# A change to a kernel

A Trainium2 kernel in raw Bass. Each change is traced through the code before it is run; then its result is given, and at the end why.

## The inputs

From the reference program:

~~~python
D_MODEL = 1024
BATCH = 1
SEQ = 512
DEPTH = 1
CTX_LEN = 256
GRID_W = 64
W_R = 1280
H_R = 5
BW = W_R // H_R
LRU_C = 8.0
CONV_R = 4
CONV_R_LEFT = 2
W_G = 1024
H_G = 8
GC = W_G // H_G
CHUNK = 128
D_FF = 2816
N_MOD = 6
EPS = 1e-6
OFF_RX = 0
OFF_RG = OFF_RX + W_R
OFF_U = OFF_RG + W_R
OFF_V = OFF_U + W_G
OFF_GR = OFF_V + W_G
OFF_GG = OFF_GR + D_MODEL
N_IN = OFF_GG + D_MODEL
_first_inputs = first_inputs
_narrow_inputs = first_inputs
CHUNK_2 = 64
SSM_WIDTH = 512
SSM_GROUP = 16
SSM_GROUPS = SSM_WIDTH // SSM_GROUP
SSM_STATE = 64
DT_MIN = 1e-3
DT_MAX = 1e-1
ATT_HEADS = 8
HEAD_DIM = 128
ATT_WIDTH = ATT_HEADS * HEAD_DIM
Q_BLOCK = 128
N_BRANCHES = 2
IN_SPLITS = (
    SSM_WIDTH,
    SSM_WIDTH + ATT_WIDTH,
    SSM_WIDTH + 2 * ATT_WIDTH,
    SSM_WIDTH + 3 * ATT_WIDTH,
    SSM_WIDTH + 3 * ATT_WIDTH + ATT_HEADS,
    SSM_WIDTH + 3 * ATT_WIDTH + ATT_HEADS + D_MODEL,
)
IN_COLS = SSM_WIDTH + 3 * ATT_WIDTH + ATT_HEADS + N_BRANCHES * D_MODEL
def setup_inputs(seed=0):
    out = dict(first_inputs(seed))
    for name, value in second_inputs(seed + 1).items():
        if name != "x":
            out[name + "_2"] = value
    return out
def setup_inputs(seed=0):
    import zlib
    import numpy as np
    out = dict(_drawn_inputs(seed))
    spreads = {}
    factors = {'mix_norm_g_2': 8.0,
     'ssm_a_re_2': 64.0,
     'ssm_a_im_2': 64.0,
     'ssm_log_step_2': 64.0,
     'ssm_b_re_2': 64.0,
     'ssm_b_im_2': 64.0,
     'ssm_c_re_2': 64.0,
     'ssm_c_im_2': 64.0,
     'fox_forget_bias_2': 4.307,
     'q_norm_g_2': 8.0,
     'k_norm_g_2': 8.0,
     'ffn_norm_g_2': 8.0,
     'peer_w_query_2': 3.311,
     'peer_sub_keys_2': 3.299,
     'peer_u_2': 3.655,
     'peer_v_2': 3.305}
    for name, (base, spread) in spreads.items():
        noise = np.random.default_rng([zlib.crc32(name.encode()), seed]).standard_normal(out[name].shape)
        drawn = base * np.exp(spread * noise) if base else spread * noise
        out[name] = __import__('jax').numpy.asarray(drawn.astype(out[name].dtype))
    for name, factor in factors.items():
        out[name] = (out[name] * factor).astype(out[name].dtype)
    return out
~~~

## The kernel

This version passes the check below. Parts that the changes do not touch are left out, as marked.

~~~python
import math
from contextlib import ExitStack
import numpy as np
import concourse.bass as bass
from concourse import mybir
F32 = mybir.dt.float32
F32R = mybir.dt.float32r
U32 = mybir.dt.uint32
ACT = mybir.ActivationFunctionType
ALU = mybir.AluOpType
AX = mybir.AxisListType.X
P = 128
T, TC = 512, 256
TX = T + TC
D = 1024
KD = D // P
# ... lines 17 to 21 left out
D_FF = 2816
NF = D_FF // P
# ... lines 24 to 26 left out
EPS = 1e-6
SSM = 512
KS = SSM // P
NS = 16
HEADS = 8
PH, PK, TOPK = 8, 128, 16
R = 5
RH = 3
NBK = 4
SLOT = 11 * P
NB = T // P
# ... lines 38 to 40 left out
SW = 2 * T + 2 * P
# ... lines 42 to 50 left out
for _n, _w in VECS:
    VCOL[_n] = _at
    _at += _w
NVEC = _at
# ... lines 55 to 66 left out
for _n in range(2 * NR):
# ... lines 68 to 77 left out
for _u in range(KD):
    stage(f"gr{_u}", ["BT"], True, lambda k, u=_u: ("gr_tanh", u + 1))
    stage(f"map{2 * _u}", ["BT"], False, lambda k, c=2 * _u: ("bt_ready", c + 1))
    stage(f"pr{_u}", ["T", "BT"], True, lambda k, u=_u: ("pr_mul", u + 1))
    stage(f"gg{_u}", ["BT"], True, lambda k, u=_u: ("gg_tanh", u + 1))
    stage(f"map{2 * _u + 1}", ["BT"], False, lambda k, c=2 * _u + 1: ("bt_ready", c + 1))
# ... lines 84 to 92 stand in the diff
        FFN += [f"down{_n // NFH}_{_u}" for _u in range(KD)]
for _name in FFN:
    if _name[0] == "g":
        stage(_name, ["BT"], True, lambda k, n=int(_name[1:]): ("ffpad_ready", n + 1))
# ... lines 97 to 105 left out
def projection(name, bank="B"):
# ... lines 107 to 109 left out
    else:
        sem = {"q": "q_ready", "k": "k_ready", "gs": "gs_tanh", "ga": "ga_tanh"}[name[:-1]]
        stage(name, [bank + "T"], True, lambda k: (sem, n + 1))
# ... lines 113 to 152 left out
TILE, BLOCK, USED, DONE, READ, FREED, HALF, WHOLE_OF, LOW = {}, {}, [], [], [], [], [], [], []
# ... lines 154 to 156 left out
    TILE[_name], BLOCK[_name], HIGH[_name] = len(USED), len(DONE), len(HIGH_DONE)
# ... lines 158 to 180 left out
def wait(eng, sem, value):
    if value > 0:
        eng.wait_ge(sem, value)
def chain(eng, sem, base=0):
    done = [0]
    def link(ins):
        done[0] += 1
        ins.then_inc(sem, 1)
        eng.wait_ge(sem, base + done[0])
        return ins
# ... lines 191 to 193 left out
    def link(ins):
        done[0] += 1
        ins.then_inc(sem, 1)
        wait(eng, sem, base + done[0] - count + 1)
        return ins
    return link
def build(nc, io):
    with ExitStack() as ctx:
        sems = {}
        def S(name):
            if name not in sems:
                sems[name] = ctx.enter_context(nc.semaphore(name))
            return sems[name]
        def sb(name, cols, dt=F32):
            return ctx.enter_context(nc.sbuf_tensor(name, [P, cols], dt))
        ring_t = sb("ring", R * D)
        wh_t, wl_t = sb("wh", RH * D, F32R), sb("wl", RH * D, F32R)
        vec, mod_t, small = sb("vec", NVEC), sb("mod", 96), sb("small", 1024)
# ... lines 212 to 215 left out
        B = 12288
        def ar(name, at, chunks, w=T, dt=F32):
# ... lines 218 to 220 left out
        psum = ctx.enter_context(nc.psum_tensor("psum", [P, 8, T], F32))
# ... lines 222 to 226 left out
        def C(name, n):
            return V(name)[:, n:n + 1]
        taken = [0]
        def sm(w, dt=F32):
            a = small[:, taken[0]:taken[0] + w]
            taken[0] += w
            assert taken[0] <= 1024
            return a
        def t3(a, w):
            return a.rearrange("p (c w) -> p c w", w=w)
        def both(name, at, chunks, w=T):
            return ar(name + "_hi", at, chunks, w, F32R), ar(name + "_lo", at + chunks * w, chunks, w, F32R)
        mod = mod_t[:, :].rearrange("p (n k) -> p n k", k=2)
# ... lines 240 to 242 left out
        nrm = [[ar(f"n{j}_{k}", at + k * w, 1, w)[:, 0, :] for k in range(6)]
# ... lines 244 to 262 left out
        bw, bt = ar("bw", B + 25600, 2, 2 * P), ar("bt", B + 26112, 2, 2 * P)
        bt1, bt2 = (ar(f"bt{k}", B + 26624 + P * k, 1, P)[:, 0, :] for k in range(2))
        u2, st = ar("u2", B, KS), ar("st", B + 2048, 4)
        qT, gaT = ar("qT", B + 4096, HEADS), ar("gaT", B + 8192, KD)
        ysh, ysl = both("ys", B + 12288, KS)
        mg2, turned = ar("mg2", B + 16384, KD), ar("turned", B + 17408, 4)
        outw, statew = ar("outw", B + 19456, 3, 2 * P), ar("statew", B + 20480, 3, SW)
        ysk, ht = ar("ysk", B + 24320, 1)[:, 0, :], ar("ht", B + 24832, 4)
# ... lines 271 to 295 left out
        a1, a2, gm = t3(sm(2 * KD), 2), sm(KD), sm(KD)
        hm2 = sm(KD)
        sp = [sm(2 * NR) for _ in range(6)]
        sp2, sp4n, hba, hbx = (sm(2 * NR) for _ in range(4))
        vss, vsd, vrs = sm(NB), sm(NB), sm(NB)
        sc = [sm(NS) for _ in range(12)]
        s_step, s_mag, s_cos, s_sin = (sm(NS) for _ in range(4))
        cr, ci = sm(NS), sm(NS)
        pw = sm(10 * 2 * NS).rearrange("p (l k s) -> p l k s", k=2, s=NS)
# ... lines 305 to 310 stand in the diff
            return slot(t, k * w, w)
        def whl(e, k, w=P):
            at = e % RH * D + k * w
            return wh_t[:, at:at + w], wl_t[:, at:at + w]
        sizes = {**{f"map{n}": (2 * P,) for n in range(NS)}, **{f"pr{n}": (5 * P, 5 * P) for n in range(KD)},
                 **{f"down{k}_{n}": (6 * P, 5 * P) for k in range(2) for n in range(KD)}}
        size = [n for name, signals, _, _ in STAGES
                for n in sizes.get(name, (D,) * sum("T" in s for s in signals))]
        def bank(b, n=T):
            return psum[:, b % NBK, 0:n]
# ... lines 321 to 328 left out
        def tile_here(eng, t):
            eng.wait_ge(S(f"tile_loaded{t % R}"), t // R * 16 + 16)
        def block_free(eng, b):
            if b >= NBK:
                name, count = READ[b - NBK]
                eng.wait_ge(S(name), count)
        def block_here(eng, b):
            eng.wait_ge(S("pe_done"), DONE[b])
        def tile_used(eng, t):
            eng.wait_ge(S("pe_done"), USED[t])
        def halves_here(eng, e):
            eng.wait_ge(S(LOW[e][0]), LOW[e][1])
        block = ctx.enter_context(nc.Block())
        @block.sync
        def _(sp):
# ... lines 344 to 423 left out
            def expert_out_tile(v):
                m, half = v // 2, v % 2
# ... lines 426 to 456 left out
        def _(pe):
            PE = S("pe_done")
            def mm(out, lhsT, rhs, first, last, **kw):
                return nc.tensor.matmul(out, lhsT, rhs, start=first, stop=last, **kw)
            def three(out, halves, act, c, first, last):
                (wh, wl), (xh, xl) = halves, act
                mm(out, wh, xh[:, c, :], first, False)
                mm(out, wh, xl[:, c, :], False, False)
                return mm(out, wl, xh[:, c, :], False, last)
            def project(name, act, ready=None, at=0, parts=(KD,), high=False):
                k, kc = 0, sum(parts)
                if high:
                    upper_free(pe, HIGH[name])
                    out = upper(HIGH[name])
                else:
                    block_free(pe, BLOCK[name])
                    out = bank(BLOCK[name])
                for i, chunks in enumerate(parts):
                    e = HALF[TILE[name] + i]
                    halves_here(pe, e)
                    for kk in range(chunks):
                        if ready:
                            pe.wait_ge(S(ready), at + k + 1)
# ... lines 480 to 485 stand in the diff
                for j, bk in enumerate(banks):
                    n = first + c * len(banks) + j
                    pe.wait_ge(S("sq_ready"), n + 1)
                    mm(psum[:, bk, :], ones[:, :], nrm[k][n % 2], c == 0, c == KD - 1).then_inc(S("sq_used"), 1)
            def summed(stage, k, first, banks, roots, **kw):
                for n in range(KD + 2):
                    if n < KD:
                        ready = {**kw, "ready": kw["ready"] if n == 0 else None}
# ... lines 494 to 496 left out
            def modulation(name, n):
# ... lines 498 to 501 left out
                last.then_inc(PE, 1)
            pe.wait_ge(S("consts_ready"), 4)
            for c in range(KD):
# ... lines 505 to 507 left out
                mm(psum[:, 5, :], ones[:, :], sq[:, 0:T], c == 0, c == KD - 1).then_inc(S("sq_used"), 1)
# ... lines 509 to 511 left out
            pe.wait_ge(S("norm_done"), KD)
# ... lines 513 to 540 left out
            def token_major(stage, read):
                for half in range(2):
                    if half:
                        pe.wait_ge(S(read), NB)
                    for kg in range(4):
# ... lines 546 to 555 left out
                        last.then_inc(PE, 1)
# ... lines 557 to 562 left out
            for hd in range(HG):
# ... lines 564 to 568 left out
                last.then_inc(PE, 1)
            def input_map(c):
                b = BLOCK[f"map{c}"]
                block_free(pe, b)
                pe.wait_ge(S("bw_ready"), c + 1)
                for k in range(2):
                    last = nc.tensor.transpose(bank(b)[:, k * P:(k + 1) * P], bw[:, c % 2, k * P:(k + 1) * P],
                                               ident[:, :])
                last.then_inc(PE, 1)
            for n in range(KD):
                project(f"gr{n}", h)
                input_map(2 * n)
                project(f"pr{n}", yr, ready="yr_ready" if n == 0 else None, parts=(5, 5))
                project(f"gg{n}", h)
# ... lines 583 to 589 stand in the diff
                    project(name, ffs, ready="ff_ready" if name == "down0_0" else None, parts=(6, 5))
# ... lines 591 to 599 stand in the diff
                wait(pe, S("xs_read"), 4 * c)
                for k in range(2):
                    last = mm(psum[:, 5 + k, :], statew[:, c % 3, 2 * T + k * P:2 * T + (k + 1) * P], u2[:, c // 4, :],
                              True, True)
# ... lines 604 to 613 stand in the diff
                b = BLOCK[f"hs{n}"]
                block_free(pe, b)
                pe.wait_ge(S("hsq_ready"), n + 1)
                mm(bank(b), ones[:, :], ht[:, n % 2, :], True, True).then_inc(PE, 1)
# ... lines 618 to 627 left out
            for name in AFTER:
# ... lines 629 to 631 left out
                if name == "glu0":
                    pe.wait_ge(S("ysg_ready"), KS)
                e = HALF[TILE[name]]
                halves_here(pe, e)
                for j in range(2):
# ... lines 637 to 640 left out
                    last.then_inc(PE, 1)
# ... lines 642 to 650 left out
            last.then_inc(PE, 1)
# ... lines 652 to 654 left out
            def scores(hd):
                pe.wait_ge(S("qk_normed"), HEADS + hd + 1)
                for qb in range(NB):
# ... lines 658 to 661 left out
                    mm(bank(b)[:, qb * P:nk], ident[:, :], maskt[:, :], False, True).then_inc(PE, 1)
# ... lines 663 to 666 left out
            for hd in range(HEADS):
                project(IN_HEADS[hd], h, high=True)
                pe.wait_ge(S("p_ready"), NB * (hd + 1))
                for kb in range(NB):
# ... lines 671 to 675 left out
                    last.then_inc(PE, 1)
# ... lines 677 to 681 left out
                upper_free(pe, b)
                for kb in range(NB):
                    pe.wait_ge(S("pt_ready"), NB * hd + kb + 1)
# ... lines 685 to 692 stand in the diff
                b = BLOCK[f"keys{n}"] if n < KEYS_FIRST else BLOCK[f"ui{n - KEYS_FIRST}"]
                block_free(pe, b)
                for tb in range(NB):
                    last = mm(bank(b)[:, tb * P:(tb + 1) * P], pq[:, n, tb * P:(tb + 1) * P],
                              keys_w[:, n // 8, n % 8 * P:(n % 8 + 1) * P], True, True)
                last.then_inc(PE, 1)
            def turn_picks(tb):
                pe.wait_ge(S("picks_ready"), tb + 1)
                wait(pe, S("picksT_ready"), tb)
# ... lines 702 to 705 left out
            def spread(n):
# ... lines 707 to 712 left out
                last.then_inc(PE, 1)
            def expert_in(j):
# ... lines 715 to 720 left out
                last.then_inc(PE, 1)
            def expert_out(v):
                m, half = v // 2, v % 2
# ... lines 724 to 748 left out
        def _(act):
# ... lines 750 to 830 left out
            for n in range(HG):
# ... lines 832 to 840 left out
                if n == NB:
                    act.wait_ge(S("v_sq"), NB)
                    A(vsd, vss, ACT.Sqrt, scale=1.0 / W_G, bias=epsc).then_inc(S("v_sd"), 1)
            high_after(TILE["mix"])
            act.wait_ge(S("yr_ready"), NR)
            def input_map(c):
                b = BLOCK[f"map{c}"]
                if c >= 2:
                    act.wait_ge(S(f"bt_parked{c % 2}"), 16 * (c // 2))
                block_here(act, b)
                A(bt[:, c % 2, :], bank(b, 2 * P), ACT.Copy).then_inc(S("bt_ready"), 1)
                act.wait_ge(S("bt_ready"), c + 1)
                act.dma_start(states_d[c][:, 2 * T:SW], bt[:, c % 2, :]).then_inc(S(f"bt_parked{c % 2}"), 16)
            for n in range(KD):
                for j, name in enumerate(("gr", "gg")):
                    b = BLOCK[f"{name}{n}"]
                    block_here(act, b)
                    wait(act, S("merged"), n - 1)
                    A(mt[:, 2 * (n % 2) + j, :], bank(b), ACT.Tanh, scale=0.5).then_inc(S(f"{name}_tanh"), 1)
# ... lines 860 to 868 left out
            def squares(k, src, first, ready):
                for c in range(KD):
                    act.wait_ge(S(ready), c + 1)
                    wait(act, S("sq_used"), first + c - 1)
                    A(nrm[k][c % 2], src[:, c, :], ACT.Square).then_inc(S("sq_ready"), 1)
            def root(k, used):
                act.wait_ge(S("sq_used"), used)
                A(nrm[k][2], psum[:, 5, :], ACT.Sqrt, scale=1.0 / D, bias=epsc).then_inc(S("sd_done"), 1)
# ... lines 877 to 885 stand in the diff
                high_after(TILE[f"out{n}"])
                act.wait_ge(S("x_mixed"), n + 1)
                wait(act, S("sq_used"), KD + n - 1)
                A(nrm[1][n % 2], x[:, n, :], ACT.Square).then_inc(S("sq_ready"), 1)
            root(1, 2 * KD)
            highs_of_h(1, None)
            act.wait_ge(S("ffpads_zero"), 2)
            def gelu(n):
                act.wait_ge(S("ffconv"), 9 * (n + 1))
                wait(act, S("ff_used"), n - 1)
                A(fge[:, n % 2, :], fcv[:, n % 2, :], ACT.Gelu_apprx_tanh).then_inc(S("ff_gelu"), 1)
            def park_table(k):
                act.wait_ge(S("table_ready"), k + 1)
                act.dma_start(states_d[4 * k:4 * k + 4, :, 0:2 * T].rearrange("c p w -> p c w"), trig[k % 2])\
                    .then_inc(S(f"tables_parked{k % 2}"), 16)
            for name in FFN:
                n, t = int(name.split("_")[-1].strip("gl")), TILE[name]
                if name[0] == "g":
                    b = BLOCK[name]
                    wait(act, S("ffconv"), 9 * (n - 1))
# ... lines 906 to 913 left out
                elif name[0] == "l":
                    high_after(t)
                    if n + 1 < NF:
                        gelu(n + 1)
                    if n == NFH:
                        tile_used(act, TILE[f"down0_{KD - 1}"] + 1)
                    act.wait_ge(S("ff_used"), n + 1)
                    A(ffs[0][:, n % NFH, :], fra[:, n % 2, :], ACT.Copy).then_inc(S("ff_high"), 1)
# ... lines 922 to 929 stand in the diff
                            k = 2 * KD + 2 * n + j
# ... lines 931 to 940 stand in the diff
                block_here(act, b)
                A(dst[:, n, :], bank(b), ACT.Copy).then_inc(S(sem), 1)
                high_after(TILE[f"{name}{n}"])
            for n in range(KS):
                copy_out("u2_", u2, "u2_ready", n)
            def head_root(n):
                b = BLOCK[f"hs{n}"]
                block_here(act, b)
                wait(act, S("qk_normed"), n - 1)
                A(ht[:, 2 + n % 2, :], bank(b), ACT.Sqrt, scale=1.0 / P, bias=epsc).then_inc(S("hsd_done"), 1)
            def to_head(name, n, upper_bank=False):
                dst, hd = (qT, kT)[n // HEADS], n % HEADS
                if upper_bank:
                    upper_here(act, HIGH[name])
                    A(dst[:, hd, :], upper(HIGH[name]), ACT.Copy).then_inc(S(f"{name[0]}_ready"), 1)
                else:
                    block_here(act, BLOCK[name])
                    A(dst[:, hd, :], bank(BLOCK[name]), ACT.Copy).then_inc(S(f"{name[0]}_ready"), 1)
                high_after(TILE[name])
# ... lines 960 to 965 stand in the diff
                if upper_bank:
                    upper_here(act, HIGH[name])
                    A(dst[:, n, :], upper(HIGH[name]), ACT.Tanh, scale=0.5).then_inc(S("ga_tanh"), 1)
                else:
# ... lines 970 to 976 stand in the diff
                if c % 4 == 1 and c > 1:
                    act.wait_ge(S("ys_read"), c // 4)
                    A(ysk, ysk, ACT.Gelu_apprx_tanh).then_inc(S("ys_gelu"), 1)
# ... lines 980 to 983 left out
            act.wait_ge(S("ys_read"), KS)
            A(ysk, ysk, ACT.Gelu_apprx_tanh).then_inc(S("ys_gelu"), 1)
            act.wait_ge(S("out_done"), NS)
            for name in AFTER:
                n = int(name[-1])
                if name[:3] == "glu":
                    block_here(act, BLOCK[name] + 1)
                    wait(act, S("glu_mul"), n - 1)
                    A(gl[:, n % 2, :], bank(BLOCK[name] + 1), ACT.Tanh, scale=0.5).then_inc(S("glu_tanh"), 1)
# ... lines 993 to 999 left out
            A(fl[1], fl[2], ACT.Exp, scale=-1.0).then_inc(S("f_act"), 1)
# ... lines 1001 to 1004 left out
            for half in range(2):
# ... lines 1006 to 1008 left out
                for tb in range(NB):
                    A(vt2[:, tb, half * 512:(half + 1) * 512], psum[:, 4 + tb, :], ACT.Copy).then_inc(S("v2_read"), 1)
            def exponentials(hd):
                for qb in range(NB):
                    at, b = NB * (hd % 2) + qb, BLOCK[f"scores{hd}"] + qb
# ... lines 1014 to 1016 left out
                    A(probs[qb], bank(b, (qb + 1) * P), ACT.Exp,
                      bias=nmx[:, at:at + 1], accum_out=rs[:, at:at + 1]).then_inc(S("p_exp"), 1)
# ... lines 1019 to 1086 left out
        def _(ve):
            v = nc.vector
            link = chain(ve, S("dve_step"))
            TT, TS, STT = v.tensor_tensor, v.tensor_scalar, v.scalar_tensor_tensor
            next_low = [0]
            def low(e):
# ... lines 1093 to 1095 left out
                TT(wl, slot(t, 0, size[t]), wh.bitcast(F32), ALU.subtract).then_inc(S("low_by_ve"), 1)
# ... lines 1097 to 1104 left out
            def split(step, dst, n, src):
                hi, lo = dst[0][:, n, :], dst[1][:, n, :]
                step(v.tensor_copy(hi, src))
                return TT(lo, src, hi.bitcast(F32), ALU.subtract)
            def log1p_exp(e, one, ln, d, w):
                link(TS(d, one, -1.0, None, ALU.add))
                link(TS(w, d, 2.0 ** -40, None, ALU.max))
                link(v.reciprocal(w, w))
                link(TT(w, w, ln, ALU.mult))
# ... lines 1114 to 1119 stand in the diff
            link(TS(sp[2], sp[1], 1.0, None, ALU.add))
            ve.sem_inc(S("sp_one"), 1)
            ve.wait_ge(S("sp_ln"), 1)
            log1p_exp(sp[1], sp[2], sp[3], sp[4], sp[5])
            link(TS(sp[4], V("lam"), -1.0, 0.0, ALU.mult, ALU.max))
            link(TT(sp[5], sp[5], sp[4], ALU.add))
            link(TS(sp2, sp[5], 2.0, None, ALU.mult))
# ... lines 1127 to 1164 left out
            def angles(batch, k, lo, hi):
                first = 4 * batch
                w, n = 2 ** k, hi - lo
                cos, sin = trig[batch % 2][:, lo:hi, 0:T], trig[batch % 2][:, lo:hi, T:2 * T]
                if k == 0:
                    link(v.memset(cos[:, :, 0:1], 1.0))
                    link(v.memset(sin[:, :, 0:1], 0.0))
                pc, ps = (pw[:, k, j, first + lo:first + hi].unsqueeze(2).to_broadcast([P, n, w]) for j in range(2))
                c0, s0, c1, s1 = cos[:, :, 0:w], sin[:, :, 0:w], cos[:, :, w:2 * w], sin[:, :, w:2 * w]
                tmp = trigw[:, 0:n * w].rearrange("p (c w) -> p c w", w=w)
                link(TT(c1, c0, pc, ALU.mult))
                link(TT(tmp, s0, ps, ALU.mult))
                link(TT(c1, c1, tmp, ALU.subtract))
                link(TT(s1, s0, pc, ALU.mult))
                link(TT(tmp, c0, ps, ALU.mult))
                link(TT(s1, s1, tmp, ALU.add))
            ve.wait_ge(S("sd_done"), 1)
            link(v.reciprocal(nrm[0][3], nrm[0][2]))
            for c in range(KD):
                TT(xc[:, c, :], xc[:, c, :], nrm[0][3], ALU.mult).then_inc(S("xc_divided"), 1)
# ... lines 1185 to 1189 left out
            TT(mod[:, 0:16, :], pm[:, 0:16, :], bm[:, 0:16, :], ALU.add).then_inc(S("mod_read"), 1)
# ... lines 1191 to 1193 left out
            def lows_of_xc(c):
                ve.wait_ge(S("h_high"), c + 1)
                TT(h[1][:, c, :], xc[:, c, 0:T], h[0][:, c, :].bitcast(F32), ALU.subtract)
                TT(hc[1][:, c, :], xc[:, c, T:TX], hc[0][:, c, :].bitcast(F32), ALU.subtract)\
                    .then_inc(S("norm_done"), 1)
            for c in range(KD):
                for k, (lo, hi) in enumerate(((0, T), (T, TX))):
                    ins = TS(xc[:, c, lo:hi], xc[:, c, lo:hi], a1[:, c, k:k + 1], mod[:, c, k:k + 1],
                             ALU.mult, ALU.add)
                ins.then_inc(S("h_raw"), 1)
                if c:
                    lows_of_xc(c - 1)
            lows_of_xc(KD - 1)
            def norm(k, roots, scale, shift, rstd=None):
                if rstd is None:
# ... lines 1209 to 1228 stand in the diff
                rest(KD - 1)
            def tap(n, k):
                return C("convw", n * KR + k)
            ve.wait_ge(S("pads_zero"), 2)
            for n in range(NR):
# ... lines 1234 to 1237 left out
                for j, (at, lo, w) in enumerate(((0, 0, T), (T + 3, T, TC))):
                    out = xr[:, n, lo:lo + w]
                    step(TS(out, pad[:, at:at + w], tap(n, 0), C("convb", n), ALU.mult, ALU.add))
                    for k in range(1, KR):
                        ins = STT(out, pad[:, at + k:at + k + w], tap(n, k), out, ALU.mult, ALU.add)
                        if j == 1 and k == KR - 1:
                            ins.then_inc(S("xr_ready"), 1)
                        else:
                            step(ins)
            ve.wait_ge(S("norm_done"), KD)
            ve.wait_ge(S("xr_ready"), NR)
            for g in range(4):
                for j in range(5):
# ... lines 1251 to 1254 left out
                    TS(la[:, j, :], lq, -1.0, 1.0, ALU.mult, ALU.add).then_inc(S("a_ready"), 1)
                    ve.wait_ge(S("gate_tanh"), 4 * n + 4)
                    STT(lb[:, j, :], ri[:, n % 2, :], 1.0, xr[:, c, :], ALU.add, ALU.mult).then_inc(S("lru_in"), 1)
# ... lines 1258 to 1286 left out
            TT(mod[:, 16:48, :], pm[:, 16:48, :], bm[:, 16:48, :], ALU.add).then_inc(S("mod_read"), 1)
# ... lines 1288 to 1296 left out
            link(v.reciprocal(vrs, vsd))
            for tb in range(NB):
                TS(vtok[:, tb, :], vtok[:, tb, :], vrs[:, tb:tb + 1], None, ALU.mult).then_inc(S("v_normed"), 1)
# ... lines 1300 to 1307 stand in the diff
                STT(t3(yg[:, hd, :], P), t3(bank(b), P), C("gv", hd),
                    bsrow[:, hd:hd + 1, :].to_broadcast([P, NB, P]), ALU.mult, ALU.add)\
                    .then_inc(S("yg_mixed"), 1)
# ... lines 1311 to 1321 left out
            def merge_mul(name, n, j):
                b = BLOCK[f"{name}{n}"]
                block_here(ve, b)
# ... lines 1325 to 1345 stand in the diff
                low_after(TILE[f"pr{n}"] + 1)
                input_map(2 * n + 1)
                merge_mul("pr", n, 0)
                low_after(TILE[f"gg{n}"])
                low_after(TILE[f"map{2 * n + 1}"])
# ... lines 1351 to 1360 left out
            def add_to_x(name, n, sem, scale):
                b = BLOCK[f"{name}{n}"]
                block_here(ve, b)
                STT(x[:, n, :], bank(b), scale, x[:, n, :], ALU.mult, ALU.add).then_inc(S(sem), 1)
# ... lines 1365 to 1373 left out
            norm(1, 2, a2, mod[:, 24:32, :])
            ve.wait_ge(S("ffpads_zero"), 2)
            def low_of_ffs(n):
# ... lines 1377 to 1384 stand in the diff
                low_after(t)
                if name[0] == "g":
                    if last_l is not None:
# ... lines 1388 to 1392 left out
                    wait(ve, S("ff_gelu"), n - 1)
# ... lines 1394 to 1399 left out
                elif name[0] == "l":
# ... lines 1401 to 1405 left out
                    wait(ve, S("ff_ready"), n - 1)
                    TT(fra[:, n % 2, :], fge[:, n % 2, :], bank(b), ALU.mult).then_inc(S("ff_used"), 1)
                    last_l = n
                    if n % NFH == NFH - 1:
                        low_of_ffs(n)
                        last_l = None
# ... lines 1412 to 1436 stand in the diff
                if c % 2:
                    low_after(TILE[f"u2_{c // 2}"])
# ... lines 1439 to 1445 stand in the diff
                ve.wait_ge(S("ysg_ready"), oc + 1)
            link(TS(dcol[:, 0:1], V("qg"), HEAD_SCALE, None, ALU.mult))
            def head_norm(n):
# ... lines 1449 to 1452 left out
                STT(dst, dst, g, ht[:, 2 + n % 2, :], ALU.mult, ALU.mult).then_inc(S("qk_normed"), 1)
            for c in range(NS):
                cc, ss = (statew[:, c % 3, k * T:(k + 1) * T] for k in range(2))
                ve.wait_ge(S("xs_done"), c + 1)
                wait(ve, S("turned"), 4 * c)
                for k, (bk, tab) in enumerate(((5, cc), (6, ss), (6, cc), (5, ss))):
                    TT(st[:, k, :], psum[:, bk, :], tab, ALU.mult).then_inc(S("xs_read"), 1)
# ... lines 1460 to 1463 left out
                for k, op in enumerate((ALU.add, ALU.subtract)):
                    ve.wait_ge(S("xs_read"), 4 * c + 2 * k + 2)
                    TT(st[:, 2 * k, :], st[:, 2 * k, :], st[:, 2 * k + 1, :], op).then_inc(step, 1)
                for k in range(2):
                    ve.wait_ge(step, 4 * c + k + 1)
# ... lines 1469 to 1474 stand in the diff
                ve.wait_ge(step, 4 * c + 4)
                STT(turned[:, 1, :], st[:, 3, :], -1.0, ss, ALU.mult, ALU.mult).then_inc(S("turned"), 1)
# ... lines 1477 to 1484 stand in the diff
            skip(KS - 1)
            halve(KS - 1)
            for name in AFTER:
# ... lines 1488 to 1493 left out
                STT(gl[:, 2 + n % 2, :], gl[:, n % 2, :], 1.0, bank(b), ALU.add, ALU.mult).then_inc(S("glu_mul"), 1)
                ve.wait_ge(S("glu_mul"), n + 1)
                ve.wait_ge(S("gs_tanh"), n + 1)
                STT(mg2[:, n, :], mg2[:, n, :], 1.0, gl[:, 2 + n % 2, :], ALU.add, ALU.mult).then_inc(S("glu_done"), 1)
# ... lines 1498 to 1503 left out
            TS(fl[0], bank(b)[0:HEADS, :], V("fbias")[0:HEADS, :], None, ALU.add).then_inc(S("f_read"), 1)
            ve.wait_ge(S("f_read"), 1)
            STT(fl[2], fl[0], -1.0, fl[0], ALU.mult, ALU.max).then_inc(S("f_abs"), 1)
            ve.wait_ge(S("f_act"), 1)
            TS(fl[3], fl[1], 1.0, None, ALU.add).then_inc(S("f_one"), 1)
# ... lines 1509 to 1520 left out
            def maxima(hd):
                at = NB * (hd % 2)
# ... lines 1523 to 1527 left out
            def shares(hd):
                at = NB * (hd % 2)
# ... lines 1530 to 1585 left out
            for n in range(16):
                ve.wait_ge(S("sc_ready"), n + 1)
                at = n * TOPK
# ... lines 1589 to 1671 left out
        def _(gp):
# ... lines 1673 to 1701 left out
def _two_pi_parts():
    out, rest = [], TWO_PI
    for bits in (9, 11):
        scale = 2.0 ** (bits - math.ceil(math.log2(rest)))
# ... lines 1706 to 1796 left out
~~~

## The check

Each version is built for the chip and then run in the instruction-level simulator with its race detector on. The run must end, and the outputs must be finite and agree with the reference within bounds. A version can fail by a data race, a semaphore race, a deadlock, NaN or inf, wrong values, a read of memory that it has not written, or a refusal by the build. The simulator fills memory that was never written with NaN and refuses most reads of bytes that still belong to an earlier tile.

## Change 1, to the kernel above

~~~diff
--- before.py
+++ after.py
@@ -84,9 +84,9 @@
     stage(f"pg{_u}", ["BT"], True, lambda k, u=_u: ("pg_mul", u + 1))
 for _u in range(KD):
     stage(f"out{_u}", ["BT"], True, lambda k, u=_u: ("x_mixed", u + 1))
-FFN = ["g0"]
+FFN = ["g0", "g1"]
 for _n in range(NF):
-    if _n + 1 < NF:
+    if 0 < _n < NF - 1:
         FFN.append(f"g{_n + 1}")
     FFN.append(f"l{_n}")
     if _n % NFH == NFH - 1:
@@ -305,6 +305,7 @@
         nmx, rs, rrs = sm(2 * NB), sm(2 * NB), sm(2 * NB)
         dcol, gsum, grec = sm(KS), sm(PH), sm(PH)
         epsc = V("eps")
+        eps_sq = sm(1)
         def slot(t, lo, n):
             return ring_t[:, t % R * D + lo:t % R * D + lo + n]
         def wchunk(t, k, w=P):
@@ -480,6 +481,16 @@
                         last = three(out, whl(e, kk), act, k, k == 0, k == kc - 1)
                         k += 1
                     last.then_inc(PE, 1)
+            def project_two(names, act, ready, at):
+                for name in names:
+                    block_free(pe, BLOCK[name])
+                    halves_here(pe, HALF[TILE[name]])
+                for k in range(KD):
+                    pe.wait_ge(S(ready), at + k + 1)
+                    lasts = [three(bank(BLOCK[name]), whl(HALF[TILE[name]], k), act, k, k == 0, k == KD - 1)
+                             for name in names]
+                lasts[0].then_inc(PE, 1)
+                lasts[1].then_inc(PE, 1)
             def column_sums(k, first, banks, roots, c):
                 if c == 0:
                     pe.wait_ge(S("sd_done"), roots)
@@ -583,7 +594,8 @@
                 input_map(2 * n + 1)
                 project(f"pg{n}", ygs, ready="yg_ready" if n == 0 else None)
             summed("out", 1, KD, (5,), 1, act=mgs, ready="mg_split")
-            for name in FFN:
+            project_two(("g0", "g1"), h, "norm_done", KD)
+            for name in FFN[2:]:
                 if name == "down1_0":
                     summed("down1_", 2, 2 * KD, (5, 6), 2, act=ffs, ready="ff_ready", at=NFH, parts=(6, 5))
                 elif name[:5] == "down0":
@@ -591,9 +603,10 @@
                 elif name[0] == "d":
                     continue
                 else:
-                    project(name, h, ready="norm_done" if name == "g0" else None, at=KD)
-            for n in range(KS):
-                project(f"u2_{n}", h, ready="norm_done" if n == 0 else None, at=2 * KD)
+                    project(name, h)
+            project_two(("u2_0", "u2_1"), h, "norm_done", 2 * KD)
+            for n in range(2, KS):
+                project(f"u2_{n}", h)
             pe.wait_ge(S("u2_ready"), KS)
             def states_in(c):
                 pe.wait_ge(S(f"state_loaded{c % 3}"), 32 * (c // 3 + 1))
@@ -604,10 +617,10 @@
                 last.then_inc(S("xs_done"), 1)
             def states_out(c):
                 if c % 4 == 0:
-                    wait(pe, S("ys_read"), c // 4)
+                    wait(pe, S("ys_read"), c // 4 - 1)
                 for k, part in enumerate((0, 2, 1, 3)):
                     pe.wait_ge(S("turned"), 4 * c + k + 1)
-                    last = mm(psum[:, 7, :], outw[:, c % 3, part // 2 * P:(part // 2 + 1) * P], turned[:, part, :],
+                    last = mm(psum[:, (7, 4)[c // 4 % 2], :], outw[:, c % 3, part // 2 * P:(part // 2 + 1) * P], turned[:, part, :],
                               c % 4 == 0 and k == 0, c % 4 == 3 and k == 3)
                 last.then_inc(S("out_done"), 1)
             def head_sum(n):
@@ -685,8 +698,9 @@
                     last = mm(upper(b)[:, kb * P:T], vt2[:, kb, hd * P:(hd + 1) * P], probsT[kb], kb == 0, kb == NB - 1)
                 last.then_inc(PE, 1)
             summed("out2_", 3, 4 * KD, (5,), 4, act=mg2s, ready="mg2_split")
-            for n in range(16):
-                project(f"query{n}", h, ready="norm_done" if n == 0 else None, at=3 * KD)
+            project_two(("query0", "query1"), h, "norm_done", 3 * KD)
+            for n in range(2, 16):
+                project(f"query{n}", h)
             pe.wait_ge(S("pq_ready"), 16)
             pe.wait_ge(S("keys_loaded"), 32)
             def key_scores(n):
@@ -877,9 +891,9 @@
             def highs_of_h(k, scale):
                 for c in range(KD):
                     act.wait_ge(S("h_raw"), k * KD + c + 1)
-                    raw = nrm[k][(4, 5, 0, 1)[c % 4]]
+                    raw = nrm[k][(4, 0, 1)[c % 3]]
                     if scale is None:
-                        A(h[0][:, c, :], raw, ACT.Copy).then_inc(S("h_high"), 1)
+                        A(h[0][:, c, :], raw, ACT.Identity, bias=mod[:, 24 + c, 0:1]).then_inc(S("h_high"), 1)
                     else:
                         A(h[0][:, c, :], raw, ACT.Copy, scale=scale[:, c:c + 1]).then_inc(S("h_high"), 1)
             for n in range(KD):
@@ -922,8 +936,12 @@
                 else:
                     high_after(t)
                     high_after(t + 1)
-                    if n == 5:
-                        park_table(2 * int(name[4]))
+                    if name == "down0_5":
+                        park_table(0)
+                    if name == "down1_3":
+                        park_table(2)
+                    if name == "down1_7":
+                        park_table(3)
                     if name[4] == "1":
                         act.wait_ge(S("x_ffn"), KD + n + 1)
                         for j in range(2):
@@ -931,10 +949,9 @@
                             wait(act, S("sq_used"), k - 1)
                             A(nrm[2][k % 2], x[:, n, :], ACT.Square, scale=C("gfin", n) if j else 1.0)\
                                 .then_inc(S("sq_ready"), 1)
-            root(2, 4 * KD)
             act.wait_ge(S("second_sum"), 2)
-            A(nrm[2][2], nrm[2][0], ACT.Sqrt, scale=1.0 / D, bias=epsc).then_inc(S("sd_done"), 1)
-            park_table(3)
+            A(nrm[2][2], nrm[2][4], ACT.Sqrt, scale=1.0 / D, bias=eps_sq).then_inc(S("sd_done"), 1)
+            A(nrm[2][5], psum[:, 5, :], ACT.Sqrt, scale=1.0 / D, bias=epsc).then_inc(S("sd_done"), 1)
             highs_of_h(2, gm)
             def copy_out(name, dst, sem, n):
                 b = BLOCK[f"{name}{n}"]
@@ -960,6 +977,8 @@
                 act.wait_ge(S(f"{name[0]}_ready"), hd + 1)
                 if n >= 2:
                     block_here(act, BLOCK[f"hs{n - 2}"])
+                else:
+                    act.wait_ge(S("x_normed"), KD)
                 A(ht[:, n % 2, :], dst[:, hd, :], ACT.Square).then_inc(S("hsq_ready"), 1)
             def to_gate(name, upper_bank=False):
                 dst, n = (mg2 if name[1] == "s" else gaT), int(name[-1])
@@ -970,7 +989,6 @@
                     block_here(act, BLOCK[name])
                     A(dst[:, n, :], bank(BLOCK[name]), ACT.Tanh, scale=0.5).then_inc(S(f"{name[:2]}_tanh"), 1)
                 high_after(TILE[name])
-            act.wait_ge(S("x_normed"), KD)
             for c in range(NS):
                 if 1 <= c <= HEADS:
                     head_root(c - 1)
@@ -1114,6 +1132,7 @@
                 link(TT(w, w, e, ALU.mult))
                 link(STT(d, d, 0.0, e, ALU.is_equal, ALU.mult))
                 link(TT(w, w, d, ALU.add))
+            link(TT(eps_sq, epsc, epsc, ALU.mult))
             link(STT(sp[0], V("lam"), -1.0, V("lam"), ALU.mult, ALU.max))
             ve.sem_inc(S("sp_abs"), 1)
             ve.wait_ge(S("sp_exp"), 1)
@@ -1209,20 +1228,23 @@
                     rstd = nrm[k][3]
                     ve.wait_ge(S("sd_done"), roots)
                     link(v.reciprocal(rstd, nrm[k][2]))
-                raws = [nrm[k][j] for j in (4, 5, 0, 1)]
+                raws = [nrm[k][j] for j in (4, 0, 1)]
                 def rest(c):
                     ve.wait_ge(S("h_high"), k * KD + c + 1)
                     if shift is None:
-                        ins = STT(h[1][:, c, :], raws[c % 4], scale[:, c:c + 1], h[0][:, c, :].bitcast(F32),
+                        ins = STT(h[1][:, c, :], raws[c % 3], scale[:, c:c + 1], h[0][:, c, :].bitcast(F32),
                                   ALU.mult, ALU.subtract)
                     else:
-                        ins = TT(h[1][:, c, :], raws[c % 4], h[0][:, c, :].bitcast(F32), ALU.subtract)
+                        ins = STT(h[1][:, c, :], raws[c % 3], shift[:, c, 0:1], h[0][:, c, :].bitcast(F32),
+                                  ALU.add, ALU.subtract)
                     ins.then_inc(S("norm_done"), 1)
                 for c in range(KD):
-                    ins = TT(raws[c % 4], x[:, c, :], rstd, ALU.mult)
-                    if shift is not None:
-                        link(ins)
-                        ins = TS(raws[c % 4], raws[c % 4], scale[:, c:c + 1], shift[:, c, 0:1], ALU.mult, ALU.add)
+                    if c >= 3:
+                        ve.wait_ge(S("norm_done"), k * KD + c - 2)
+                    if shift is None:
+                        ins = TT(raws[c % 3], x[:, c, :], rstd, ALU.mult)
+                    else:
+                        ins = STT(raws[c % 3], x[:, c, :], scale[:, c:c + 1], rstd, ALU.mult, ALU.mult)
                     ins.then_inc(S("h_raw"), 1)
                     if c:
                         rest(c - 1)
@@ -1300,8 +1322,22 @@
             for n in range(NB + 1, HG):
                 low_after(TILE[f"u{n}"])
             low_after(TILE["mix"])
+            def input_map(c):
+                t = TILE[f"map{c}"]
+                tile_here(ve, t)
+                bre, bim = wchunk(t, 0), wchunk(t, 1)
+                if c >= 2:
+                    tile_used(ve, TILE[f"map{c - 2}"])
+                wait(ve, S("bw_ready"), c)
+                TS(bt1, bim, ci[:, c:c + 1], None, ALU.mult).then_inc(S("map_step"), 1)
+                TS(bt2, bre, ci[:, c:c + 1], None, ALU.mult).then_inc(S("map_step"), 1)
+                ve.wait_ge(S("map_step"), 2 * c + 1)
+                STT(bw[:, c % 2, 0:P], bre, cr[:, c:c + 1], bt1, ALU.mult, ALU.subtract)
+                ve.wait_ge(S("map_step"), 2 * c + 2)
+                STT(bw[:, c % 2, P:2 * P], bim, cr[:, c:c + 1], bt2, ALU.mult, ALU.add).then_inc(S("bw_ready"), 1)
             ve.wait_ge(S("yr_ready"), NR)
             ve.wait_ge(S("bsrow_loaded"), 16)
+            input_map(0)
             for hd in range(HG):
                 b = BLOCK["mix"] + hd
                 block_here(ve, b)
@@ -1325,21 +1361,9 @@
                 ve.wait_ge(S(("gr_tanh", "gg_tanh")[j]), n + 1)
                 STT(mt[:, 2 * (n % 2) + j, :], mt[:, 2 * (n % 2) + j, :], 1.0, bank(b), ALU.add, ALU.mult)\
                     .then_inc(S(f"{name}_mul"), 1)
-            def input_map(c):
-                t = TILE[f"map{c}"]
-                tile_here(ve, t)
-                bre, bim = wchunk(t, 0), wchunk(t, 1)
-                if c >= 2:
-                    tile_used(ve, TILE[f"map{c - 2}"])
-                wait(ve, S("bw_ready"), c)
-                TS(bt1, bim, ci[:, c:c + 1], None, ALU.mult).then_inc(S("map_step"), 1)
-                TS(bt2, bre, ci[:, c:c + 1], None, ALU.mult).then_inc(S("map_step"), 1)
-                ve.wait_ge(S("map_step"), 2 * c + 1)
-                STT(bw[:, c % 2, 0:P], bre, cr[:, c:c + 1], bt1, ALU.mult, ALU.subtract)
-                ve.wait_ge(S("map_step"), 2 * c + 2)
-                STT(bw[:, c % 2, P:2 * P], bim, cr[:, c:c + 1], bt2, ALU.mult, ALU.add).then_inc(S("bw_ready"), 1)
             for n in range(KD):
-                input_map(2 * n)
+                if n:
+                    input_map(2 * n)
                 low_after(TILE[f"gr{n}"])
                 low_after(TILE[f"map{2 * n}"])
                 low_after(TILE[f"pr{n}"])
@@ -1377,8 +1401,15 @@
                 ve.wait_ge(S("ff_high"), n + 1)
                 TT(ffs[1][:, n % NFH, :], fra[:, n % 2, :], ffs[0][:, n % NFH, :].bitcast(F32), ALU.subtract)\
                     .then_inc(S("ff_ready"), 1)
-            turns = [(0, 0, 4), (1, 0, 4), (2, 0, 4), (3, 0, 4)], [(4, 0, 4), (5, 0, 4), (6, 0, 4)], [(7, 0, 4)], \
-                [(8, 0, 2), (8, 2, 4)]
+            small_steps = [(0, 0, 4), (1, 0, 4), (2, 0, 4), (3, 0, 4), (4, 0, 4)]
+            turns = small_steps, [(5, 0, 4), (6, 0, 4)], [(7, 0, 4), (8, 0, 1)], [(8, 1, 2), (8, 2, 3), (8, 3, 4)]
+            angles_at = {f"down0_{n}": (n // 4, turns[n % 4]) for n in range(KD)}
+            for n, steps in enumerate((small_steps[:3], small_steps[3:], [(5, 0, 4)], [(6, 0, 4)])):
+                angles_at[f"l{16 + n}"] = 2, steps
+            angles_at["down1_0"] = 2, [(7, 0, 4)]
+            angles_at["down1_1"] = 2, [(8, 0, 2), (8, 2, 4)]
+            for n in range(4):
+                angles_at[f"down1_{n + 2}"] = 3, turns[n]
             last_l = None
             for name in FFN:
                 n, t = int(name.split("_")[-1].strip("gl")), TILE[name]
@@ -1412,25 +1443,26 @@
                 else:
                     low_after(t + 1)
                     half = int(name[4])
-                    if half and n % 4 == 0:
-                        ve.wait_ge(S(f"tables_parked{n // 4}"), 16)
-                    for k, lo, hi in turns[n % 4]:
-                        angles(2 * half + n // 4, k, lo, hi)
-                    if n % 4 == 3:
+                    add_to_x(f"down{half}_", n, "x_ffn", mod_t[:, 2 * n + 80:2 * n + 81])
+                if name in angles_at:
+                    batch, steps = angles_at[name]
+                    if batch >= 2 and steps[0][0] == 0:
+                        ve.wait_ge(S(f"tables_parked{batch % 2}"), 16)
+                    for k, lo, hi in steps:
+                        angles(batch, k, lo, hi)
+                    if steps[-1] in ((8, 3, 4), (8, 2, 4)):
                         ve.sem_inc(S("table_ready"), 1)
-                    add_to_x(f"down{half}_", n, "x_ffn", mod_t[:, 2 * n + 80:2 * n + 81])
             ve.wait_ge(S("x_ffn"), 2 * KD)
-            r1, r13, work = nrm[2][3], nrm[2][4], nrm[2][0]
+            second, r1, rstd = nrm[2][4], nrm[2][5], nrm[2][3]
+            ve.wait_ge(S("sq_used"), 4 * KD)
+            TS(second, psum[:, 5, :], EPS, None, ALU.mult).then_inc(S("second_sum"), 1)
+            ve.wait_ge(S("second_sum"), 1)
+            TT(second, second, psum[:, 6, :], ALU.add).then_inc(S("second_sum"), 1)
             ve.wait_ge(S("sd_done"), 3)
-            link(v.reciprocal(r1, nrm[2][2]))
-            TT(work, psum[:, 6, :], r1, ALU.mult).then_inc(S("second_sum"), 1)
-            ve.wait_ge(S("second_sum"), 1)
-            TT(work, work, r1, ALU.mult).then_inc(S("second_sum"), 1)
+            link(v.reciprocal(rstd, nrm[2][2]))
+            norm(2, 3, gm, None, rstd)
             ve.wait_ge(S("sd_done"), 4)
-            link(v.reciprocal(r13, nrm[2][2]))
-            rstd = nrm[2][2]
-            link(TT(rstd, r13, r1, ALU.mult))
-            norm(2, 4, gm, None, rstd)
+            link(v.reciprocal(r1, r1))
             ve.wait_ge(S("norm_done"), 3 * KD)
             for c in range(KD):
                 STT(x[:, c, :], x[:, c, :], C("gfin", c), r1, ALU.mult, ALU.mult).then_inc(S("x_normed"), 1)
@@ -1439,7 +1471,7 @@
             ve.wait_ge(S("x_normed"), KD)
             def skip(oc):
                 ve.wait_ge(S("out_done"), 4 * oc + 4)
-                STT(ysk, u2[:, oc, :], C("dskip", oc), psum[:, 7, :], ALU.mult, ALU.add).then_inc(S("ys_read"), 1)
+                STT(ysk, u2[:, oc, :], C("dskip", oc), psum[:, (7, 4)[oc % 2], :], ALU.mult, ALU.add).then_inc(S("ys_read"), 1)
             def halve(oc):
                 ve.wait_ge(S("ys_gelu"), oc + 1)
                 split(link, (ysh, ysl), oc, ysk).then_inc(S("ysg_ready"), 1)
@@ -1469,6 +1501,8 @@
                     v.tensor_tensor_scan(st[:, 2 * k + 1, :], mag, st[:, 2 * k, :], 0.0, ALU.mult, ALU.add)\
                         .then_inc(step, 1)
                 wait(ve, S("out_done"), c)
+                if c % 4 == 0 and c:
+                    skip(c // 4 - 1)
                 ve.wait_ge(step, 4 * c + 3)
                 TT(turned[:, 0, :], st[:, 1, :], cc, ALU.mult).then_inc(S("turned"), 1)
                 STT(turned[:, 2, :], st[:, 1, :], -1.0, ss, ALU.mult, ALU.mult).then_inc(S("turned"), 1)
@@ -1477,8 +1511,6 @@
                 STT(turned[:, 3, :], st[:, 3, :], -1.0, cc, ALU.mult, ALU.mult).then_inc(S("turned"), 1)
                 if 2 <= c < HEADS + 2:
                     head_norm(c - 2)
-                if c % 4 == 0 and c:
-                    skip(c // 4 - 1)
                 if c % 4 == 1 and c > 1:
                     halve(c // 4 - 1)
             low_after(TILE[BESIDE[NS - 1]])
~~~

### Trace

1. Hunks in order.
 - FFN list: loop condition and seed.
 - `eps_sq = sm(1)`: one new column in `small`.
 - `project_two`: two projections interleaved over two banks, for g0/g1, u2_0/u2_1 and query0/query1.
 - `states_out`: bank 7 becomes (7,4), with a looser `ys_read` wait.
 - `highs_of_h` and `norm`: three raw buffers (4,0,1); the shift moves into Identity's bias and an STT.
 - `park_table`: calls move.
 - Final root: `second_sum`, `sd_done` and nrm[2][2..5] are reworked.
 - `x_normed` wait on ACT: moved into the head square.
 - `eps_sq` is written by VE.
 - `input_map` is defined earlier, and `input_map(0)` runs ahead of the mix loop.
 - `angles_at`: table steps are respread.
 - `skip` moves earlier in the VE loop.

2. FFN order. The old list ran g0, (g1,l0), (g2,l1) and so on, up to g21 at n=20. The new list is g0,g1; n=0 gives l0; n=1 gives g2,l1; n=20 gives g21 (20 < 21); n=21 gives l21. The sequence is identical, so the TILE and BLOCK numbers stand.

3. `small` size. Printed allocations are 16+8+8+8, 6·20, 4·20, 12, 12·16, 64, 32, 320, 24, 4+8+8 = 904, then 905. Lines 271-295 are left out, so the full total cannot be formed; growth is one column. `link(TT(eps_sq, epsc, epsc, ALU.mult))` precedes a read of `V("lam")` from the same `vec`; the load wait is in left-out lines. ACT's read follows `second_sum` from VE, so the writer is ordered first.

4. `project_two`. Could g1's halves wait on work that g0 must finish? g1's half-slot is that of out6 (RH=3), and `high_after(TILE[f"out{n}"])` runs for every out before `highs_of_h`. GpSimd's matching lows are in left-out lines. g1's block is four after out5's, whose READ is `x_mixed` 6, already emitted. For u2_1, `high_after(t + 1)` and `low_after(t + 1)` run at down1_7, likewise early. The banks are consecutive mod 4, hence different, so each `start` clears only its own bank. `lasts[0]` and `lasts[1]` are the k=7 finals; the Trainium skill states that matmuls complete in program order, so `pe_done` keeps its order.

5. Raw rotation of three. At c=3 VE waits `norm_done` k·8+1, from `rest(0)`, issued at c=1. At c=7 it waits k·8+5; `rest(5)` was issued at c=6, so 6 are available. `rest(0)` itself waited for `h_high`, so ACT has read raw 0. Values: raw = x·scale·rstd; high = raw + mod[24+c]; low = (raw + shift) − high. That is the old result with the shift applied later. Bias is a [P,1] slice of `mod`, and Identity is an ordinary function.

6. Final norm. Old: r1 = (S1/D+e)^-1/2, with the product r1·r13 = ((S2/D) + e(S1/D+e))^-1/2. New: sqrt((S2 + e·S1)/D + e²), the same quantity. VE waits `sq_used` 32, the last of 8+8+16 increments, so banks 5 and 6 and nrm[2][0..1] are finished with. `TT(second, second, psum[:, 6, :], ALU.add)` has one PSUM input, legal. ACT touches bank 5 only after `second_sum` 2, when both VE PSUM reads are complete: no bank conflict.

7. Buffers there. ACT reads nrm[2][4] and signals `sd_done` 3; VE takes the reciprocal and then overwrites nrm[2][4] as raw 0. ACT writes nrm[2][5], which no raw uses now, and signals 4; VE waits 4 before `reciprocal(r1, r1)`, linked. The next bank 5 writer is `states_in(0)`, after PE waits `u2_ready` 4, raised by ACT instructions behind the bank 5 sqrt on a strict FIFO. `summed("out2_", ..., 4)` still sees four roots.

8. Angles. down0_0..3 carry batch 0: levels 0-4; 5,6; 7 and (8,0,1); (8,1,2),(8,2,3),(8,3,4), and the last signals `table_ready` 1. down0_7 gives 2. l16..l19 do levels 0-2, 3-4, 5, 6; down1_0 does 7; down1_1 does 8, giving 3. down1_2..5 do batch 3, giving 4. Every column quarter is covered, and the scratch is at most 512 columns, as before. l16 waits `tables_parked0` 16, from park 0 at down0_5. down1_2 waits `tables_parked1` 16, from park 1, issued in a left-out line.

9. Does parking deadlock? ACT at down1_3 waits `table_ready` 3, from VE's down1_1. At down1_7 it waits 4, from VE's down1_5, which needs PE's down1_5, which needs column sums up to c=2 and so squares ACT has already issued. No cycle closes.

10. Banks 7 and 4. c=0..3 use 7, c=4..7 use 4; c=8 waits `ys_read` 1 (skip 0 read bank 7), c=12 waits 2 (skip 1 read bank 4). `skip(oc)` reads the matching bank. At VE c=4, `skip(0)` needs `out_done` 4, just awaited. `skip(1)` at c=8 overwrites `ysk` after `halve(0)` at c=5. Projections in this loop use `b % NBK`, banks 0-3. The later bank 4 writers follow `ysg_ready`, past `skip(3)`.

11. `x_normed` move. Before it, ACT can now write `qT[:,0]` at B+4096. Does that alias nrm[2][5] or `x`? The nrm offsets are left out; the wait still guards `ht`, where the Square lands. Nothing printed shows an overlap.

12. `input_map(0)` early writes `bw` at B+25600 and `bt1`/`bt2` at B+26624 before the mix reads finish. Are `vtok` or `bsrow` there? Those offsets are left out. Its tile is a few past mix; VE has already issued `low_after(TILE["mix"])`, so its slot is releasable. `bw_ready` and `map_step` counts are unchanged, since c=0 is merely emitted earlier and skipped by `if n:`.

13. Weighing. Arithmetic, counts and bank ordering close. The riskiest new access is ACT's sqrt from bank 5 beside VE's reads, closed by `act.wait_ge(S("second_sum"), 2)`. The remaining doubt is unseen arena aliasing in steps 11 and 12, which would be a data race. The forecast is a pass.

Verdict before the run: it passes the check (chance of passing: 74 in 100).

### Result

The version passed the check. It also gave the right result on a Trainium2 chip.

## Why change 1 passed

A near version failed with a data race:

~~~text
RaceCondition: Single-core race (core 0)
WRITE(n1_4_65) without proper synchronization with prior op READ(n1_4_65) which is DVE instruction #624, but this WRITE is only synchronized with DVE instructions through #623.
[cut]
~~~

From that version to this one:

~~~diff
--- before.py
+++ after.py
@@ -1240,4 +1240,6 @@
                     ins.then_inc(S("norm_done"), 1)
                 for c in range(KD):
+                    if c >= 3:
+                        ve.wait_ge(S("norm_done"), k * KD + c - 2)
                     if shift is None:
                         ins = TT(raws[c % 3], x[:, c, :], rstd, ALU.mult)
~~~

The tightest place is the cut from four raw buffers to three in `norm`. VE issues raw0, raw1, `rest(0)`, raw2, `rest(1)`, and then at c=3 the new raw into `raws[0]`, which `rest(0)` read. What keeps it right is `if c >= 3: ve.wait_ge(S("norm_done"), k * KD + c - 2)`: at k=1, c=3 it waits for 9, and the ninth increment comes from that `rest(0)`.

The near version lacks only this wait. Its last wait before the write is `h_high` 10 inside `rest(1)`. ACT raises that after `h_raw` 10, which raw1 raises. So VE knows its own work only through raw1, one instruction before `rest(0)`. The message says exactly that: "synchronized with DVE instructions through #623", with the read at #624. The buffer n1_4 is `nrm[1][4]`, `raws[0]`; the c=3 write is the likely one.

With the four old buffers, raw4 came after `rest(2)`, whose `h_high` 11 follows raw2, issued after `rest(0)`, so that read was covered.

The deciding rule, that VE's issue order alone does not order this write after the read, comes from the message. The Trainium skill states only that the pipeline flush does not make a same-engine read-after-write safe. The near version on a chip: not run.

The trace in hindsight. Step 5 decided it: it quotes the wait and names `rest(0)` as the source of k·8+1. It checks that the increments arrive and that ACT has read raw 0, but never says that VE's own read in `rest(0)` would otherwise race. Step 13 then ranks the bank 5 sqrt as riskiest, while the near failure lay in the raws.

Step 4 does not trace query0/query1. Steps 4, 8, 9, 10, 11 and 12 lean partly on left-out lines: GpSimd's lows, park 1, the column-sum lag, the upper banks and arena offsets. The pass settles the aliasing doubts of steps 11 and 12 for the simulated run; the chip's right result agrees but is no race check.

To carry over. When a change shortens a rotation of buffers on one engine, find the last wait before each reuse and trace which of that engine's own instructions it proves finished; a handshake through another engine may cover the producer but not the engine's own later read.
